# A change to a kernel

A Trainium2 kernel in Tile. Each change is traced through the code before it is run; then its result is given, and at the end why.

## The inputs

From the reference program:

~~~python
D_MODEL = 2048
BATCH = 1
SEQ = 512
DEPTH = 2
PLE_DIM = 256
FOX_HEADS = 16
FOX_HEAD_DIM = 64
FOX_W = FOX_HEADS * FOX_HEAD_DIM
Q_BLOCK = 128
RWKV_HEADS = 16
RWKV_HEAD_SIZE = 64
RWKV_W = RWKV_HEADS * RWKV_HEAD_SIZE
RWKV_DECAY_LORA = 64
RWKV_ICLR_LORA = 64
RWKV_SHIFT_COLS = 3 * RWKV_W + RWKV_DECAY_LORA + RWKV_ICLR_LORA
AB_COLS = 4 * FOX_W + FOX_HEADS + RWKV_SHIFT_COLS + RWKV_W
AB_OUT = FOX_W + RWKV_W
GMLP_W = D_MODEL
GMLP_GROUPS = 16
GMLP_GROUP_CH = GMLP_W // GMLP_GROUPS
GMLP_CHUNK = 128
C_COLS = 3 * GMLP_W
N_AB_LAYERS = (DEPTH + 1) // 2
N_C_LAYERS = DEPTH // 2
RMS_EPS = 1e-6
LN_EPS = 1e-5
RWKV_GN_EPS = 64e-5
kernel_name = 'hybrid_fox_rwkv7_gmlp_sandwich_ple'
_drawn_inputs = setup_inputs
def setup_inputs(seed: int = 0) -> dict:
    key = jax.random.key(seed)
    ks = iter(jax.random.split(key, 40))
    nrm = lambda shape, scale: scale * jax.random.normal(next(ks), shape, jnp.float32)
    uni = lambda shape, lo, hi: jax.random.uniform(next(ks), shape, jnp.float32, lo, hi)
    E, C = N_AB_LAYERS, N_C_LAYERS
    return {
        'x': nrm((BATCH, SEQ, D_MODEL), 1.0),
        'p': nrm((DEPTH, BATCH, SEQ, PLE_DIM), 1.0),
        'norm_pre': 1.0 + nrm((DEPTH, D_MODEL), 0.02),
        'norm_post': 1.0 + nrm((DEPTH, D_MODEL), 0.02),
        'ab_w_in': nrm((E, D_MODEL, AB_COLS), D_MODEL ** -0.5),
        'fox_f_bias': uni((E, FOX_HEADS), 1.0, 5.0),
        'rwkv_mu': uni((E, RWKV_SHIFT_COLS), 0.0, 1.0),
        'rwkv_w0': uni((E, RWKV_W), -6.0, 1.0),
        'rwkv_w2': nrm((E, RWKV_DECAY_LORA, RWKV_W), 0.1),
        'rwkv_a0': nrm((E, RWKV_W), 0.1),
        'rwkv_a2': nrm((E, RWKV_ICLR_LORA, RWKV_W), 0.1),
        'rwkv_k_k': 0.85 + nrm((E, RWKV_W), 0.05),
        'rwkv_k_a': 1.0 + nrm((E, RWKV_W), 0.05),
        'rwkv_r_k': nrm((E, RWKV_HEADS, RWKV_HEAD_SIZE), 0.1),
        'rwkv_ln_g': 1.0 + nrm((E, RWKV_W), 0.02),
        'rwkv_ln_b': nrm((E, RWKV_W), 0.02),
        'ab_w_out': nrm((E, AB_OUT, D_MODEL), AB_OUT ** -0.5),
        'c_w_in': nrm((C, D_MODEL, C_COLS), D_MODEL ** -0.5),
        'c_ln_g': 1.0 + nrm((C, GMLP_W), 0.02),
        'c_ln_b': nrm((C, GMLP_W), 0.02),
        'c_w_s': nrm((C, GMLP_GROUPS, GMLP_CHUNK, GMLP_CHUNK), GMLP_CHUNK ** -0.5),
        'c_b_s': 1.0 + nrm((C, GMLP_GROUPS, GMLP_CHUNK), 0.01),
        'c_w_out': nrm((C, GMLP_W, D_MODEL), GMLP_W ** -0.5),
        'ple_w_proj': nrm((DEPTH, PLE_DIM, D_MODEL), PLE_DIM ** -0.5),
        'ple_w_gate': nrm((DEPTH, D_MODEL, D_MODEL), D_MODEL ** -0.5),
    }
def setup_inputs(seed=0):
    import zlib
    import numpy as np
    out = dict(_drawn_inputs(seed))
    spreads = {}
    factors = {'norm_post': 3.005,
     'rwkv_ln_g': 3.903,
     'rwkv_ln_b': 3.858,
     'c_ln_g': 8.0,
     'c_ln_b': 8.0,
     'c_b_s': 8.0}
    for name, (base, spread) in spreads.items():
        noise = np.random.default_rng([zlib.crc32(name.encode()), seed]).standard_normal(out[name].shape)
        drawn = base * np.exp(spread * noise) if base else spread * noise
        out[name] = __import__('jax').numpy.asarray(drawn.astype(out[name].dtype))
    for name, factor in factors.items():
        out[name] = (out[name] * factor).astype(out[name].dtype)
    return out
~~~

## The kernel

This version passes the check below. Parts that the changes do not touch are left out, as marked.

~~~python
# ... lines 1 to 5 stand in the diff
from concourse.masks import make_identity
F32 = mybir.dt.float32
F32R = mybir.dt.float32r
AF = mybir.ActivationFunctionType
ALU = mybir.AluOpType
AX = mybir.AxisListType
PSUM = bass.MemoryType.PSUM
P = 128
T = 512
D = 2048
KT = D // P
HP = 100000
GC = 4
# ... lines 19 to 23 left out
LNSET = "natural_log_exp_and_others"
C_Q, C_K, C_V, C_FA, C_GA = 0, 1024, 2048, 3072, 3088
C_R, C_RK, C_RV, C_LO, C_GB = 4112, 5136, 6160, 7184, 7312
C_GATES = [C_GA + n * P for n in range(8)] + [C_GB + n * P for n in range(8)]
AHEAD = C_GATES[:2:-1] + [C_V + n * P for n in range(8)]
# ... lines 29 to 31 left out
even = lambda n, first, last: [WIN * (first + (last - first) * k / (n - 1)) for k in range(n)]
# ... lines 33 to 35 left out
PREP = even(11, 1.3, 1.78)
PREP1 = even(11, 0.0, 0.24)
OPS = even(4, 1.83, 1.97), even(4, 0.06, 0.28)
OPS1 = even(4, 0.27, 0.38), even(4, 0.42, 0.56)
HEAD = even(2, 0.03, 0.18), even(2, 0.4, 0.6)
HEAD1 = even(2, 0.41, 0.48), even(2, 0.6, 0.7)
TOKENS = [1.03 * WIN], [0.02 * WIN]
WARM = 12
BLOCKS = [slice(n, n + 32) for n in range(0, P, 32)]
# ... lines 45 to 51 stand in the diff
}
def f(ap):
    return ap.bitcast(F32)
class Net:
    def __init__(self, tc, ins, out):
        self.tc = tc
        self.nc = tc.nc
        self.i = ins
# ... lines 60 to 62 left out
    def nm(self, s):
        self.n += 1
        return f"{s}_{self.n}"
    def t(self, pool, shape, tag, dt=F32, bufs=None):
        if bufs is None:
            bufs = BUFS.get(tag)
        if bufs is None:
            return pool.tile(shape, dt, tag=tag, name=self.nm(tag))
        return pool.tile(shape, dt, tag=tag, name=self.nm(tag), bufs=bufs)
# ... lines 72 to 74 left out
    def constants(self, cp, sp):
        nc, i = self.nc, self.i
        self.ident = self.t(cp, [P, P], "ident")
        make_identity(nc, self.ident)
        self.ones = self.t(cp, [P, P], "ones")
        nc.vector.memset(self.ones, 1.0)
        self.epsc = self.t(cp, [P, 4], "epsc")
        for j, v in enumerate((RMS_EPS, LN_EPS, GN_EPS, 1.0)):
            nc.vector.memset(self.epsc[:, j : j + 1], v)
        self.cols = {}
    def columns(self, n, cp, sp, ps, tag):
# ... lines 86 to 102 left out
        pt = self.t(ps, [P, 512], tag)
        nc.tensor.transpose(pt[:, :rows], st[:rows, :], self.ident[:rows, :rows])
        ct = self.t(cp, [P, rows], f"col{rows}")
        nc.vector.tensor_copy(ct, pt[:, :rows])
        o = 0
        for name, r in grp:
            self.cols[name] = ct[:, o : o + r]
            o += r
    def stream(self, wap, c0, n, kts, gen):
        nc = self.nc
        per = 512 // n if n >= P else 4
        rawk = min(2 * per, len(kts))
        for r0 in range(0, len(kts), rawk):
            raw = self.t(self.wraw, [P, 1024], "raw")
            rv = raw[:, : rawk * n].rearrange("p (k c) -> p k c", c=n)
            k0 = kts[r0]
            nc.sync.dma_start(
                rv, wap[k0 * P : (k0 + rawk) * P, c0 : c0 + n].rearrange("(k p) c -> p k c", p=P)
            )
            for s in range(0, rawk, per):
                m = min(per, rawk - s)
# ... lines 124 to 139 stand in the diff
            self.beat()
        return acc
    def weave(self, side):
        for _, step in self.side:
            step()
        self.side, self.beats = list(side), 0
    def beat(self):
        self.beats += 1
        while self.side and self.side[0][0] <= self.beats:
            self.side.pop(0)[1]()
    def led(self, gen, nk, pre):
        for k in range(nk):
            if pre is not None:
                pre(k)
            yield next(gen)
    def dense_tm(self, wap, c0, n, xhi, xlo, ps, tag="mm", pre=None):
        nc = self.nc
        nk = KT if pre is not None else len(xhi)
        accs = [self.t(ps, [P, T], tag) for _ in range(4)]
        for k, hi, lo in self.led(self.stream(wap, c0, n, list(range(nk)), None), nk, pre):
            for m in range(4):
                xh = xhi[k][:, m * P : (m + 1) * P]
                xl = xlo[k][:, m * P : (m + 1) * P]
                nc.tensor.matmul(accs[m][:, :n], xh, hi, start=(k == 0), stop=False)
                nc.tensor.matmul(accs[m][:, :n], xh, lo, start=False, stop=False)
                nc.tensor.matmul(accs[m][:, :n], xl, hi, start=False, stop=(k == nk - 1))
        return accs
    def split(self, src, scale, hi, lo):
        nc = self.nc
        nc.scalar.activation(hi, src, AF.Copy, scale=scale)
        return nc.vector.scalar_tensor_tensor(lo, src, scale, f(hi), ALU.mult, ALU.subtract)
# ... lines 171 to 183 left out
        for pp in BLOCKS:
# ... lines 185 to 205 left out
        same = self.same = {}
# ... lines 207 to 221 left out
        nc, same = self.nc, self.same
# ... lines 223 to 229 left out
        hi = self.t(pool, [P, T], tag + "h", F32R)
        lo = self.t(pool, [P, T], tag + "l", F32R)
# ... lines 232 to 236 left out
        acc = self.t(ps, [P, T], "pp")
        for j, part in enumerate(parts):
            nc.tensor.matmul(acc, mat, part, start=(j == 0), stop=(j == 1))
        return acc
    def lora_w(self, pr, wp):
        nc = self.nc
        for q, name in enumerate(("rwkv_w2", "rwkv_a2")):
            src = self.t(wp, [P, P], f"w2a2{q}")
# ... lines 245 to 251 left out
        acc = self.t(ps, [P, T], "pp")
# ... lines 253 to 255 left out
    def ln_exp(self, x, src, pre, post, after=None):
# ... lines 257 to 270 left out
        nc.scalar.activation(out, acc, AF.Copy, scale=om)
# ... lines 272 to 274 left out
    def rwkv_prep(self, pr, st, wp, ps):
# ... lines 276 to 282 left out
        nc.scalar.activation(sg, pz, AF.Sigmoid, bias=col("rwkv_w0"))
# ... lines 284 to 286 left out
        last = nc.scalar.activation(a, pa, AF.Sigmoid, bias=col("rwkv_a0"))
# ... lines 288 to 329 left out
    def rwkv_ops(self, st, h, wp):
# ... lines 331 to 337 left out
        for q in range(2):
            pp = slice(q * 64, q * 64 + 64)
# ... lines 340 to 351 left out
    def rwkv_head(self, st, h, wp, ps):
# ... lines 353 to 358 left out
        AT, A32, off, flip = (x[:, h * GC : h * GC + GC] for x in st["hd"])
# ... lines 360 to 366 left out
        for n, pp in enumerate(BLOCKS):
# ... lines 368 to 402 left out
        for a, src in enumerate((slice(0, 64), slice(64, 128))):
# ... lines 404 to 409 left out
    def rwkv_inverse(self, st, wp, ps):
# ... lines 411 to 414 left out
        diag = [(pp, pp) for pp in BLOCKS]
# ... lines 416 to 450 left out
        for pp in BLOCKS:
# ... lines 452 to 496 left out
    def rwkv_fin(self, pr, st, wp, ps):
# ... lines 498 to 509 left out
        rs = self.t(wp, [P, T], "gn")
        self.ln_exp(rs, pv, dict(bias=self.epsc[:, 2:3]), -0.5)
# ... lines 512 to 520 left out
        nc.gpsimd.tensor_tensor(Yt, Yt, bv, ALU.add)
        nc.sync.dma_start(self.yd[pr], Yt)
        yield
    def rwkv_all(self, dense, first, wp, ps):
        nc, tc = self.nc, self.tc
        sts = {}
        def start(pr):
# ... lines 528 to 531 left out
            for c0, m, dst in ((C_RK, 8, st["k"]), (C_R, 0, st["r"]), (C_RV, 16, st["v"])):
                acc = first.pop(0) if first else dense(c0 + pr * P)
                with tc.high_priority(HP):
                    self.shifted(acc, m + pr, dst, wp)
        def ahead():
            c0 = AHEAD[len(self.ahead)]
            acc = dense(c0)
            y = self.t(self.wsp, [P, T], "wlo")
            nc.scalar.copy(y, acc)
            self.ahead[c0] = self.gd[len(self.ahead)]
            nc.sync.dma_start(self.ahead[c0], y)
        prep = lambda pr: self.rwkv_prep(pr, sts[pr], wp, ps)
        ops = lambda pr, h: self.rwkv_ops(sts[pr], h, wp)
        head = lambda pr, h: self.rwkv_head(sts[pr], h, wp, ps)
        tokens = lambda pr, h: self.rwkv_tokens(sts[pr], h, wp, ps)
        inverse = lambda pr: self.rwkv_inverse(sts[pr], wp, ps)
        chain = lambda pr, h: self.rwkv_chain(sts[pr], h, wp, ps)
        fin = lambda pr: self.rwkv_fin(pr, sts[pr], wp, ps)
# ... lines 550 to 556 stand in the diff
            lead.append((at, lambda gen=gen: [0 for _ in gen]))
        self.weave(lead)
        start(1)
        for _ in range(EARLY[0]):
            ahead()
        todo = []
        def put(pr, n, step):
            todo.append((1 + 2 * WIN * pr + n, step))
        def run(pr, make, *args_places):
            *args, places = args_places
            gen = []
            def step():
                if not gen:
                    gen.append(make(*args))
                next(gen[0], None)
            for n in places:
                put(pr, n, step)
            put(pr, places[-1], lambda: [0 for _ in gen[0]])
# ... lines 575 to 579 left out
        for pr in range(8):
# ... lines 581 to 584 left out
            if pr > 0:
                run(pr, fin, pr - 1, FIN)
            if pr < 7:
                if pr == 0:
                    run(pr, prep, 1, PREP1)
                    run(pr, ops, 1, 0, OPS1[0])
                run(pr, ops, pr + 1, 1, OPS[1] if pr else OPS1[1])
                for h in range(NG):
                    run(pr, head, pr + 1, h, (HEAD if pr else HEAD1)[h])
                run(pr, inverse, pr + 1, STAGE)
                run(pr, tokens, pr + 1, 0, TOKENS[0])
            if pr < 6:
                run(pr, prep, pr + 2, PREP)
                run(pr, ops, pr + 2, 0, OPS[0])
        self.weave(sorted(todo, key=lambda x: x[0]))
        for pr, n in enumerate(BESIDE):
            if pr < 6:
# ... lines 602 to 612 stand in the diff
        raw = self.t(self.wraw, [P, 1024], "raw")[:, : KT * H].rearrange("p (k c) -> p k c", c=H)
        nc.sync.dma_start(raw, W[:, C_FA : C_FA + H].rearrange("(k p) c -> p k c", p=P))
        parts = []
        for k in (slice(0, KT // 2), slice(KT // 2, KT)):
            both = self.t(self.wsp, [P, 512], "whi", F32R)[:, : KT // 2 * 3 * H]
            v = both.rearrange("p (k a c) -> p k a c", a=3, c=H)
            with self.tc.high_priority(self.wpri):
                for j in range(2):
                    nc.scalar.copy(v[:, :, j], raw[:, k])
                nc.vector.tensor_tensor(v[:, :, 2], raw[:, k], f(v[:, :, 0]), ALU.subtract)
            parts += [both[:, j * 3 * H : (j + 1) * 3 * H] for j in range(KT // 2)]
        acc = self.t(ps, [P, T], "mm")
        for k in range(KT):
            nc.tensor.matmul(acc[0 : 3 * H], parts[k], xhi[k], start=(k == 0), stop=(k == KT - 1))
            if k < KT - 1:
                nc.tensor.matmul(acc[0:H], parts[k][:, 0:H], xlo[k], start=False, stop=False)
            if k == KT - 2:
                nc.tensor.matmul(acc[0:H], parts[k + 1][:, 0:H], xlo[k + 1], start=False, stop=False)
        fb = self.t(cp, [H, 1], "fb")
        nc.sync.dma_start(fb, i["fox_f_bias"].rearrange("a h -> h a"))
        z = self.t(wp, [P, T], "s")[0:H]
        nc.vector.tensor_copy(z, acc[0:H])
        nc.vector.tensor_tensor(z, z, acc[2 * H : 3 * H], ALU.add)
        e = self.t(wp, [P, T], "bt")[0:H]
        nc.scalar.activation(e, z, AF.Abs, bias=fb)
        nc.scalar.activation(e, e, AF.Exp, scale=-1.0)
        nc.scalar.activation(e, e, AF.Ln, bias=self.epsc[0:H, 3:4])
        nc.vector.tensor_scalar(z, z, fb, 0.0, ALU.add, ALU.min)
        nc.vector.tensor_tensor(z, z, e, ALU.subtract)
        one = self.t(wp, [P, T], "vt2")[0:H]
# ... lines 643 to 659 stand in the diff
        for q, own in enumerate(halves):
            nc.scalar.copy(Q[q][own], acc[own])
            nc.vector.tensor_tensor(Q[q][halves[1 - q]], acc[own], f(Q[q][own]), ALU.subtract)
        acc = ak()
        for q, own in enumerate(halves):
            for pp in halves:
                nc.scalar.copy(KH[q][pp], acc[own])
            for pp in halves:
                nc.vector.tensor_tensor(KL[q][pp], acc[own], f(KH[q][own]), ALU.subtract)
        vT = self.t(wp, [P, T], "vT")
        if cols[2] in self.ahead:
            nc.sync.dma_start(vT, self.ahead[cols[2]])
        else:
            nc.scalar.copy(vT, av())
        def tokens():
            pv = self.t(ps, [P, 4, P], self.tm())
            for m in range(4):
                nc.tensor.transpose(pv[:, m, :], vT[:, m * P : (m + 1) * P], self.ident)
            for q in range(2):
                v4 = V[q].rearrange("p (m t) -> p m t", t=P)
                src = pv[:, :, q * 64 : q * 64 + 64]
                nc.scalar.copy(v4[:, :, 0:64], src)
                nc.vector.tensor_tensor(v4[:, :, 64:128], src, f(v4[:, :, 0:64]), ALU.subtract)
        return (Q, KH, KL, V), tokens
    def fox_pair(self, pr, ld, y, scale, wp, ps):
        ld, tokens = ld
        GAP, FS, FT, FV, FW = (n * scale for n in FOX)
        side = [(FW, tokens)]
        for q, head in enumerate(zip(*ld)):
            st = {}
            for b in range(4):
                n = 4 * q + b
                side.append((GAP * n + FS, lambda st=st, b=b, q=q, head=head: self.fox_scores(2 * pr + q, b, st, head, wp, ps)))
                side.append((GAP * n + FT, lambda st=st, b=b: self.fox_probs(b, st, wp, ps)))
            side.append((GAP * n + FV, lambda st=st, q=q, head=head: self.fox_values(q, st, head, y, ps)))
        return sorted(side, key=lambda x: x[0])
    def fox_scores(self, h, b, st, head, wp, ps):
        nc = self.nc
        Q, KH, KL, _ = head
# ... lines 699 to 702 left out
        W = (b + 1) * P
# ... lines 704 to 724 left out
    def fox_probs(self, b, st, wp, ps):
        nc = self.nc
        s, W = st["s", b], (b + 1) * P
        pt = self.t(ps, [P, T], self.tm())
# ... lines 729 to 731 left out
        hi, lo = (x[:, 0 : b + 1, b, :] for x in st["PT"])
# ... lines 733 to 747 left out
    def row_rstd(self, acc, dst, after):
        n = acc.shape[0]
        self.ln_exp(dst, acc, dict(bias=self.epsc[0:n, 0:1], scale=1.0 / D), -0.5, after)
    def ple_x(self, layer, dp, ps):
# ... lines 752 to 755 left out
        for j in range(2):
            pt = self.t(ps, [P, T], "mm")
            for m in range(4):
                nc.tensor.transpose(pt[:, m * P : (m + 1) * P], pt_in[:, m, j * P : (j + 1) * P], self.ident)
            hi = self.t(dp, [P, T], f"phi{j}", F32R)
            lo = self.t(dp, [P, T], f"plo{j}", F32R)
            nc.scalar.copy(hi, pt)
            nc.vector.tensor_tensor(lo, pt, f(hi), ALU.subtract)
            his.append(hi)
            los.append(lo)
        return his, los
    def slot(self, kind, n, dt=F32R):
        pool = self.xp if kind == "xl" else self.ya
        return self.t(pool, [P, T], f"{kind}{n}", dt)
# ... lines 770 to 773 left out
    def x_pair(self, n):
        return self.xh(n), self.slot("xl", n)
    def finish(self, src, hi, lo):
        nc = self.nc
        nc.scalar.copy(hi, src)
        nc.vector.tensor_tensor(lo, src, f(hi), ALU.subtract)
    def gated(self, n, t, wp, tag, place):
        g = self.t(wp, [P, T], tag)
        self.nc.vector.tensor_tensor(g, self.y[n], t, ALU.mult)
# ... lines 783 to 795 stand in the diff
                    nc.tensor.matmul(accs[j], hi[:, js], xhi[k], start=(k == 0), stop=False)
                    nc.tensor.matmul(accs[j], hi[:, js], xlo[k], start=False, stop=False)
                    nc.tensor.matmul(accs[j], lo[:, js], xhi[k], start=False, stop=(k == nk - 1))
# ... lines 799 to 810 stand in the diff
            early(n)
        next(filler)
        with tc.high_priority(HP):
            pt = self.t(ps, [P, T], "mm")
            nc.tensor.matmul(pt, self.ones, accq, start=True, stop=True)
            self.row_rstd(pt, self.rstdB, last)
# ... lines 817 to 824 stand in the diff
            out[0].append(hi)
            out[1].append(lo)
        return update
    def run(self):
        tc = self.tc
        with ExitStack() as ctx:
            pool = lambda name, bufs: ctx.enter_context(tc.tile_pool(name=name, bufs=bufs))
# ... lines 832 to 838 stand in the diff
            self.fd = self.t(dp, [16, T], "fd")
# ... lines 840 to 846 stand in the diff
    def rest(self, cp):
        nc, tc, i = self.nc, self.tc, self.i
        npre, npost = self.cols["norm_pre"], self.cols["norm_post"]
        with ExitStack() as ctx:
# ... lines 851 to 863 stand in the diff
                    for n, acc in self.dense_all(i["ple_w_proj"][0], 0, self.pops, ps, 4):
                        pj.append(self.slot("yh", n, F32))
                        nc.scalar.copy(pj[n], acc)
                        if n == 3:
# ... lines 868 to 874 stand in the diff
                sg = self.t(wp, [P, T], "sg")
                after = nc.scalar.activation(sg, acc, AF.Sigmoid)
                nc.vector.tensor_tensor(sg, sg, pj[n], ALU.mult)
                nc.vector.tensor_tensor(h[n], h[n], sg, ALU.add)
                accq = self.add_sq(accq, h[n], n, wp)
                hi, lo = self.slot("yh", n), self.slot("yl", n)
                self.split(h[n], npre[:, 16 + n : 17 + n], hi, lo)
                cops[0].append(hi)
                cops[1].append(lo)
            yops = self.layer_c(cp, cops, accq, after, wp, ps)
            with ExitStack() as c2:
                pp = c2.enter_context(tc.tile_pool(name="pp1", bufs=1))
                pj, ops = [], ([], [])
                def early(n):
                    if n == 8:
                        self.pops = self.ple_x(1, pp, ps)
                def filler():
                    phi, plo = self.pops
                    for g in range(4):
                        accs = self.dense_tm(i["ple_w_proj"][1], g * T, T, phi, plo, ps)
                        for m in range(4):
                            pj.append(self.slot("yh", g * 4 + m, F32))
                            nc.scalar.copy(pj[-1], accs[m])
                        if g == 0:
                            yield
                update = self.post_norm(
                    i["c_w_out"][0], npost[:, 16:32], yops, "yl", h, ops,
                    wp, ps, early, filler(),
                )
                res = [None] * KT
                def tokens(g):
                    for m in range(4):
                        pt = self.t(ps, [P, T], "mm")
# ... lines 908 to 913 left out
                for c0, n in [(g * T, T) for g in range(3)] + [(3 * T + c, T // 2) for c in (0, T // 2)]:
# ... lines 915 to 917 left out
                    accs = self.dense_tm(i["ple_w_gate"][1], c0, n, *ops, ps, pre=None if g else update)
# ... lines 919 to 927 left out
    def add_sq(self, accq, src, n, wp):
# ... lines 929 to 935 left out
        eng = nc.vector if n == KT - 1 else nc.gpsimd
        eng.tensor_tensor(accq, accq, sq, ALU.add)
        return accq
    def layer_c(self, cp, ops, accq, after, wp, ps):
        nc, tc, i = self.nc, self.tc, self.i
        W = i["c_w_in"][0]
        xhi, xlo = ops
        first = self.dense_tm(W, D, T, xhi, xlo, ps)
        pt = self.t(ps, [P, T], "mm")
        nc.tensor.matmul(pt, self.ones, accq, start=True, stop=True)
# ... lines 946 to 952 left out
        with ExitStack() as c2:
            vp = c2.enter_context(tc.tile_pool(name="vp", bufs=1))
            st = self.t(vp, [P, 4, 4, 6], "bst")
            for g in range(4):
                accs = self.dense_tm(W, D + g * T, T, xhi, xlo, ps) if g else first
                self.xh(4 * g, F32)
                v.append(self.xhb)
                for m in range(4):
                    vs = v[g][:, m, :]
                    last = nc.scalar.activation(vs, accs[m], AF.Gelu, scale=rc[:, m, 0:1])
# ... lines 963 to 975 left out
            for g in range(KT):
# ... lines 977 to 984 left out
                row = lambda j: bc[:, j : j + 1, :].broadcast_to([P, 4, P])
# ... lines 986 to 1005 left out
                def mix(g=g, u=u, w2=w2, vh=vh, vl=vl, bs=row(2)[:, 0:2]):
                    y.append(self.slot("xl", g, F32))
                    y3 = y[g].rearrange("p (m t) -> p m t", t=P)
                    for m in (0, 2):
# ... lines 1010 to 1017 left out
                        nc.vector.tensor_tensor(ym, pm[:, :, 0], bs, ALU.add)
                        nc.vector.tensor_tensor(ym, ym, pm[:, :, 1], ALU.add)
                    nc.gpsimd.tensor_tensor(y[g], y[g], u, ALU.mult)
            yops, self.y = ([], []), y
            for n in range(KT):
                acc = self.dense_fm(W, 2 * D + n * P, xhi, xlo, ps)
# ... lines 1024 to 1026 left out
                nc.vector.tensor_tensor(t, acc, self.rstdB, ALU.mult)
                nc.scalar.activation(t, t, AF.Silu)
                hi, lo = self.gated(n, t, wp, "sq", self.x_pair)
                yops[0].append(hi)
                yops[1].append(lo)
        return yops
    def enter(self, W, xhi, xlo, rc, xs, cp, ps):
        nc, tc, i = self.nc, self.tc, self.i
        with tc.high_priority(9 * HP):
            self.constants(cp, xs)
            first = nc.scalar.preload_act_table_set(LNSET)
        xt = [self.t(xs, [P, D], f"xt{m}", bufs=1) for m in range(4)]
        with tc.high_priority(8 * HP):
            for m in range(3):
                nc.sync.dma_start(xt[m], i["x"][0, m * P : (m + 1) * P, :])
            idle = self.t(ps, [P, T], "pp")
            for _ in range(WARM):
                nc.tensor.matmul(idle[:, :P], self.ones, self.ones, start=True, stop=True)
            self.columns(0, cp, xs, ps, "mm")
            nc.sync.dma_start(xt[3], i["x"][0, 3 * P : T, :])
# ... lines 1047 to 1080 stand in the diff
            hi, lo = (self.t(xs, [P, D], f"xt{m}", F32R, bufs=1) for m in range(2))
            for q in range(4):
                nc.sync.dma_start(
                    raw[:, q, :].rearrange("p (k c) -> p k c", c=P),
                    W[4 * q * P : (4 * q + 4) * P, c0 : c0 + P].rearrange("(k p) c -> p k c", p=P),
# ... lines 1086 to 1127 stand in the diff
        self.wpri, self.weng = WPRI, nc.vector
        return accs
    def layer_ab(self, cp, pool):
        nc, tc, i = self.nc, self.tc, self.i
        W = i["ab_w_in"][0]
        psA = tc.tile_pool(name="psA", bufs=2, space=PSUM)
        ps = psA.__enter__()
        xhi, xlo = [], []
        dense = lambda c0: self.dense_fm(W, c0, xhi, xlo, ps)
        with ExitStack() as ctx:
            rc = ctx.enter_context(tc.tile_pool(name="rc", bufs=1))
            with tc.tile_pool(name="xs", bufs=2) as xs:
                lo, *first = self.enter(W, xhi, xlo, rc, xs, cp, ps)
            rw = ctx.enter_context(tc.tile_pool(name="rw", bufs=1))
            LO = self.t(rw, [P, T], "a")
            self.shifted(lo, 24, LO, rw)
            nc.scalar.activation(LO[0:64], LO[0:64], AF.Tanh)
            self.LOp = [self.t(rc, [P, T], f"LOp{q}", F32R) for q in range(2)]
            for q, tl in enumerate(self.LOp):
                own, oth = (slice(x * 64, x * 64 + 64) for x in (q, 1 - q))
                nc.scalar.copy(tl[own], LO[own])
                nc.vector.tensor_tensor(tl[oth], LO[own], f(tl[own]), ALU.subtract)
            self.rwkv_all(dense, first, rw, ps)
        self.weng = nc.vector
        self.ya = pool("ya", 1)
        for n in range(16):
            self.y[n] = self.slot("yl", n, F32)
# ... lines 1155 to 1178 stand in the diff
    "rwkv_a0", "rwkv_a2", "rwkv_k_k", "rwkv_k_a", "rwkv_r_k", "rwkv_ln_g", "rwkv_ln_b", "ab_w_out",
    "c_w_in", "c_ln_g", "c_ln_b", "c_w_s", "c_b_s", "c_w_out", "ple_w_proj", "ple_w_gate",
]
def kernel(**inputs):
    import numpy as _np
    import concourse.bacc as _bacc
    from concourse.bass_utils import run_bass_kernel_spmd as _run
    nc = _bacc.Bacc("TRN2", target_bir_lowering=False, num_devices=1)
    arrays, args = {}, {}
    for name in _INS:
        a = _np.ascontiguousarray(inputs[name])
        arrays[f"in_{name}_dram"] = a
        args[name] = nc.dram_tensor(
            f"in_{name}_dram", a.shape, mybir.dt.from_np(a.dtype), kind="ExternalInput"
        ).ap()
    out = nc.dram_tensor("out_0_dram", (1, T, D), F32, kind="ExternalOutput").ap()
    with tile.TileContext(nc) as tc:
        Net(tc, args, out).run()
    r = _run(nc, [arrays], core_ids=[0])
    return r.results[0]["out_0_dram"]
~~~

## The check

Each version is built for the chip and then run in the instruction-level simulator with its race detector on. The run must end, and the outputs must be finite and agree with the reference within bounds. A version can fail by a data race, a semaphore race, a deadlock, NaN or inf, wrong values, a read of memory that it has not written, or a refusal by the build. The simulator fills memory that was never written with NaN and refuses most reads of bytes that still belong to an earlier tile. Tile gives a tile its slot at its first write; tiles of one tag take their slots in the order in which the code first writes them, while other ready work may be reordered; a deadlock over slots is found when the kernel is built. The race detector takes semaphore waits and drains, with what follows from them, as order. Queue order serves between TensorE's matmuls and transposes, except in the row-tile case below; on another engine it does not order a compute instruction's write after an earlier compute instruction's read, whatever the distance. It also counts as data races, when nothing orders them, two engines on one PSUM bank and 32-partition quadrant, reads included; two matmuls from different row tiles of one tiling mode into one bank and quadrant; and two Pool instructions in which different Q7 cores both read or both write the same 16 partitions, the cores being counted from each operand's start partition. A wait on an engine's compute instruction covers its earlier compute instructions. Most reads of SBUF or PSUM bytes last written under another tensor's name are refused, padding included.

## Change 1, to the kernel above

~~~diff
--- before.py
+++ after.py
@@ -1,5 +1,5 @@
 import math
-from contextlib import ExitStack
+from contextlib import ExitStack, nullcontext
 import concourse.bass as bass
 import concourse.tile as tile
 from concourse import mybir
@@ -45,7 +45,7 @@
 WPRI = HP + HP // 2
 CPRI = 60
 SPRI = 80
-FOX = 5, 2, 8.25, 12.5, 3
+FOX = 5, 4, 11.5, 15.5, 5
 BUFS = {
     "r": 2, "k": 2, "v": 3, "rkb": 3, "Pd": 1, "PC": 3, "GR": 4, "AM": 1, "BKt": 2, "SV": 2,
     "UV": 2, "pp": 1, "g": 1, "Bs": 2, "AT": 1, "X": 1, "R": 1, "T": 1, "Yt": 2, "tm0": 1, "tm1": 1,
@@ -124,16 +124,18 @@
                 hi = self.t(self.wsp, [P, 512], "whi", F32R)
                 lo = self.t(self.wsp, [P, 512], "wlo", F32R)
                 src = raw[:, s * n : (s + m) * n]
-                with self.tc.high_priority(self.wpri):
+                with self.tc.high_priority(self.wpri), self.behind():
                     nc.scalar.copy(hi[:, : m * n], src)
                     self.weng.tensor_tensor(lo[:, : m * n], src, f(hi[:, : m * n]), ALU.subtract)
                 for j in range(m):
                     yield r0 + s + j, hi[:, j * n : (j + 1) * n], lo[:, j * n : (j + 1) * n]
-    def dense_fm(self, wap, c0, xhi, xlo, ps):
+    def behind(self):
+        return self.tc.issue_after(self.gate_ins) if self.gate_ins else nullcontext()
+    def dense_fm(self, wap, c0, xhi, xlo, ps, kts=None):
         nc = self.nc
         nk = len(xhi)
         acc = self.t(ps, [P, T], "mm")
-        for k, hi, lo in self.stream(wap, c0, P, list(range(nk)), None):
+        for k, hi, lo in self.stream(wap, c0, P, kts or list(range(nk)), None):
             nc.tensor.matmul(acc, hi, xhi[k], start=(k == 0), stop=False)
             nc.tensor.matmul(acc, hi, xlo[k], start=False, stop=False)
             nc.tensor.matmul(acc, lo, xhi[k], start=False, stop=(k == nk - 1))
@@ -550,7 +552,7 @@
         start(0)
         lead, at = [], 0.5
         gens = prep(0), ops(0, 0), ops(0, 1), head(0, 0), head(0, 1), inverse(0), tokens(0, 0)
-        for gen, n, pace in zip(gens, (11, 4, 4, 2, 2, 10, 1), (1.5, 1.2, 1.2, 2, 2, 2.6, 2)):
+        for gen, n, pace in zip(gens, (11, 4, 4, 2, 2, 10, 1), (1.3, 1, 1, 3.5, 3.5, 2.4, 2)):
             for _ in range(n):
                 lead.append((at, lambda gen=gen: next(gen, None)))
                 at += pace
@@ -602,11 +604,11 @@
                 start(pr + 2)
             for _ in range(n):
                 ahead()
-        self.weave([])
-        with tc.high_priority(HP):
-            list(fin(7))
+        end = fin(7)
+        self.weave([(2 + 3.5 * j, lambda: next(end, None)) for j in range(8)])
         for _ in range(EARLY[1]):
             ahead()
+        self.weave([])
     def fox_setup(self, W, xhi, xlo, cp, wp, ps):
         nc, i = self.nc, self.i
         H = 16
@@ -643,17 +645,19 @@
         nc.vector.memset(one, 1.0)
         c = self.t(wp, [P, T], "vT")[0:H]
         nc.vector.tensor_tensor_scan(c, one, z, 0.0, ALU.mult, ALU.add)
+        yield
         pt = self.t(ps, [P, 4, H], self.tm())
         for m in range(4):
             nc.tensor.transpose(pt[:, m, :], c[:, m * P : (m + 1) * P], self.ident[0:H, 0:H])
         self.c8 = self.t(cp, [P, 4, H], "c8")
         nc.vector.tensor_scalar(self.c8, pt, 8.0, None, ALU.mult)
-        nc.vector.tensor_scalar(z, c, -8.0, None, ALU.mult)
+        self.fox_ready = nc.vector.tensor_scalar(z, c, -8.0, None, ALU.mult)
         nc.sync.dma_start(self.fd, z)
+        yield
     def fox_load(self, pr, cols, dense, wp, ps):
         nc = self.nc
         aq, ak, av = [lambda c=c: dense(c) for c in cols]
-        place = lambda j: self.slot("yh", pr % 2 * 8 + j)
+        place = lambda j: self.slot("yh", (1 - pr % 2) * 8 + j)
         Q, KH, KL, V = ([place(2 * j + q) for q in range(2)] for j in range(4))
         halves = [slice(0, 64), slice(64, 128)]
         acc = aq()
@@ -783,13 +787,13 @@
         hi, lo = place(n)
         self.finish(g, hi, lo)
         return hi, lo
-    def dense_all(self, wap, c0, ops, ps, wide=1, pre=None):
+    def dense_all(self, wap, c0, ops, ps, wide=1, pre=None, kts=None):
         nc = self.nc
         xhi, xlo = ops
         nk = KT if pre is not None else len(xhi)
         for g in range(wide):
             accs = [self.t(ps, [P, T], "mm") for _ in range(4)]
-            src = self.stream(wap, c0 + g * T, T, list(range(nk)), None)
+            src = self.stream(wap, c0 + g * T, T, kts or list(range(nk)), None)
             for k, hi, lo in self.led(src, nk, None if g else pre):
                 for j in range(4):
                     js = slice(j * P, (j + 1) * P)
@@ -799,12 +803,12 @@
             for j in range(4):
                 yield g * 4 + j, accs[j]
         for n in range(4 * wide, KT):
-            yield n, self.dense_fm(wap, c0 + n * P, xhi, xlo, ps)
-    def post_norm(self, wap, gname, ops, place, h, out, wp, ps, early, filler):
+            yield n, self.dense_fm(wap, c0 + n * P, xhi, xlo, ps, kts)
+    def post_norm(self, wap, gname, ops, place, h, out, wp, ps, early, filler, kts=None):
         nc, tc = self.nc, self.tc
         gcol = lambda n: gname[:, n : n + 1]
         accq, y2 = None, []
-        for n, acc in self.dense_all(wap, 0, ops, ps, 3):
+        for n, acc in self.dense_all(wap, 0, ops, ps, 3, None, kts):
             accq = self.add_sq(accq, acc, n, wp)
             y2.append(self.slot(place, n, F32))
             last = nc.scalar.activation(y2[n], acc, AF.Copy, scale=gcol(n))
@@ -817,8 +821,7 @@
         for _ in filler:
             pass
         def update(n):
-            eng = nc.gpsimd if n % 2 else nc.vector
-            eng.tensor_tensor(y2[n], y2[n], self.rstdB, ALU.mult)
+            nc.vector.tensor_tensor(y2[n], y2[n], self.rstdB, ALU.mult)
             nc.vector.tensor_tensor(h[n], h[n], y2[n], ALU.add)
             hi, lo = self.x_pair(n)
             self.finish(h[n], hi, lo)
@@ -832,7 +835,6 @@
             cp, xp = pool("cp", 1), pool("xp", 1)
             self.wraw, self.wsp = pool("wraw", 2), pool("wsp", 4)
             self.xp = xp
-            self.rstdB = self.t(cp, [P, T], "rstdB")
             dp = ctx.enter_context(tc.tile_pool(name="dp", bufs=1, space=bass.MemoryType.DRAM))
             self.yd = [self.t(dp, [P, T], f"yd{n}") for n in range(8)]
             self.gd = [self.t(dp, [P, T], f"gd{n}") for n in range(len(AHEAD))]
@@ -840,7 +842,7 @@
             self.xd = self.t(dp, [P, KT, T], "xd")
             self.ahead = {}
             self.weng = tc.nc.vector
-            self.side, self.beats = [], 0
+            self.side, self.beats, self.gate_ins = [], 0, None
             self.y = [None] * 16
             self.layer_ab(cp, pool)
             self.rest(cp)
@@ -851,13 +853,13 @@
             pool = lambda name, bufs, **k: ctx.enter_context(tc.tile_pool(name=name, bufs=bufs, **k))
             ps = pool("psB", 8, space=PSUM)
             hp, wp = pool("hp", 1), pool("wp", 2)
+            self.rstdB = self.t(cp, [P, T], "rstdB")
             h = [self.t(hp, [P, T], f"h{n}") for n in range(KT)]
-            for n in range(KT):
-                nc.sync.dma_start(h[n], self.xd[:, n, :])
             with ExitStack() as c2:
                 pp = c2.enter_context(tc.tile_pool(name="pp0", bufs=1))
                 pj, ops = [], ([], [])
                 def early(n):
+                    nc.sync.dma_start(h[n], self.xd[:, n, :])
                     if n == 8:
                         self.pops = self.ple_x(0, pp, ps)
                 def filler():
@@ -868,7 +870,7 @@
                             yield
                 update = self.post_norm(
                     i["ab_w_out"][0], npost[:, 0:16], self.yops, "xl", h, ops,
-                    wp, ps, early, filler(),
+                    wp, ps, early, filler(), self.ykts,
                 )
             accq, cops = None, ([], [])
             for n, acc in self.dense_all(i["ple_w_gate"][0], 0, ops, ps, 3, update):
@@ -1047,34 +1049,82 @@
         gpre = self.cols["norm_pre"]
         H = D // 2
         xT = self.t(xs, [P, KT, T], "xT", bufs=1)
+        rB = self.t(xs, [P, T], "rB", bufs=1)
         ss, rs = self.t(xs, [P, 4, 2], "ss"), self.t(xs, [P, 4], "rs")
-        with tc.high_priority(4 * HP), tc.issue_after(first.ins):
-            pr = self.t(ps, [P, T], "pp")
-            for m in range(4):
-                ms = slice(m * P, (m + 1) * P)
-                with tc.high_priority(HP):
-                    junk = self.t(xs, [P, H], "junk", bufs=1)
-                    nc.scalar.activation(junk, xt[m][:, 0:H], AF.Square, accum_out=ss[:, m, 0:1])
-                    junk = self.t(xs, [P, H], "junkv", bufs=1)
-                    nc.vector.tensor_tensor_reduce(
-                        junk, xt[m][:, H:D], xt[m][:, H:D], 1.0, 0.0, ALU.mult, ALU.add, ss[:, m, 1:2]
-                    )
-                    nc.vector.tensor_tensor(ss[:, m, 0:1], ss[:, m, 0:1], ss[:, m, 1:2], ALU.add)
-                    self.row_rstd(ss[:, m, 0:1], rs[:, m : m + 1], None)
-                    diag = self.t(xs, [P, P], "diag", bufs=1)
-                    nc.vector.tensor_scalar(diag, self.ident, rs[:, m : m + 1], None, ALU.mult)
-                for q in range(4):
-                    pt = self.t(ps, [P, T], ("tm0", "tm1", "ch", "g")[q])
-                    for e in range(4):
-                        k = 4 * q + e
-                        nc.tensor.transpose(
-                            pt[:, e * P : (e + 1) * P], xt[m][:, k * P : (k + 1) * P], self.ident
-                        )
-                    eng = nc.vector.tensor_copy if q % 2 else nc.scalar.copy
-                    eng(xT[:, 4 * q : 4 * q + 4, ms], pt.rearrange("p (e t) -> p e t", t=P))
-                nc.tensor.matmul(pr[:, ms], self.ones, diag, start=True, stop=True)
-            rB = self.t(xs, [P, T], "rB", bufs=1)
-            nc.scalar.copy(rB, pr)
+        last = {}
+        def turn(eng, op, *args, **kw):
+            with ExitStack() as c:
+                if eng in last:
+                    c.enter_context(tc.issue_after(last[eng].ins))
+                last[eng] = op(*args, **kw)
+        def squares(m):
+            junk = self.t(xs, [P, H], "junk", bufs=1)
+            turn("act", nc.scalar.activation, junk, xt[m][:, 0:H], AF.Square, accum_out=ss[:, m, 0:1])
+            junk = self.t(xs, [P, H], "junkv", bufs=1)
+            turn(
+                "dve", nc.vector.tensor_tensor_reduce,
+                junk, xt[m][:, H:D], xt[m][:, H:D], 1.0, 0.0, ALU.mult, ALU.add, ss[:, m, 1:2],
+            )
+            turn("dve", nc.vector.tensor_tensor, ss[:, m, 0:1], ss[:, m, 0:1], ss[:, m, 1:2], ALU.add)
+        def rstd(m):
+            r = rs[:, m : m + 1]
+            turn("act", nc.scalar.activation, r, ss[:, m, 0:1], AF.Ln, bias=self.epsc[:, 0:1], scale=1.0 / D)
+            turn("act", nc.scalar.activation, r, r, AF.Exp, scale=-0.5)
+        def diagonal(m):
+            diag.append(self.t(xs, [P, P], "diag"))
+            turn("dve", nc.vector.tensor_scalar, diag[m], self.ident, rs[:, m : m + 1], None, ALU.mult)
+        def row(m):
+            turn("pe", nc.tensor.matmul, pr[:, m * P : (m + 1) * P], self.ones, diag[m], start=True, stop=True)
+        def flip(m):
+            for q in range(4):
+                pts[m, q] = pt = self.t(ps, [P, T], ("tm0", "tm1", "ch", "g")[q])
+                for e in range(4):
+                    k = 4 * q + e
+                    turn("pe", nc.tensor.transpose, pt[:, e * P : (e + 1) * P], xt[m][:, k * P : (k + 1) * P], self.ident)
+        def out(m, q):
+            op = ("act", nc.scalar.copy), ("dve", nc.vector.tensor_copy)
+            src = pts.pop((m, q)).rearrange("p (e t) -> p e t", t=P)
+            turn(*op[q % 2], xT[:, 4 * q : 4 * q + 4, m * P : (m + 1) * P], src)
+        pts, diag, pr = {}, [], self.t(ps, [P, T], "pp")
+        last["act"] = first
+        with tc.high_priority(4 * HP):
+            squares(0)
+            flip(0)
+            rstd(0)
+            out(0, 0)
+            out(0, 1)
+            squares(1)
+            diagonal(0)
+            out(0, 2)
+            out(0, 3)
+            rstd(1)
+            flip(1)
+            out(1, 0)
+            out(1, 1)
+            diagonal(1)
+            squares(2)
+            out(1, 2)
+            out(1, 3)
+            rstd(2)
+            row(0)
+            row(1)
+            flip(2)
+            squares(3)
+            diagonal(2)
+            out(2, 0)
+            out(2, 1)
+            rstd(3)
+            diagonal(3)
+            out(2, 2)
+            out(2, 3)
+            row(2)
+            flip(3)
+            row(3)
+            out(3, 0)
+            turn("act", nc.scalar.copy, rB, pr)
+            out(3, 1)
+            out(3, 2)
+            out(3, 3)
         self.wpri, self.weng = 0, nc.vector
         def whole(c0):
             raw = self.t(self.xp, [P, 4, T], "xh3", F32)
@@ -1086,42 +1136,45 @@
                 )
             def parts(q):
                 s = slice(q * T, (q + 1) * T)
-                nc.scalar.copy(hi[:, s], raw[:, q])
-                nc.vector.tensor_tensor(lo[:, s], raw[:, q], f(hi[:, s]), ALU.subtract)
+                with self.behind():
+                    nc.scalar.copy(hi[:, s], raw[:, q])
+                    nc.vector.tensor_tensor(lo[:, s], raw[:, q], f(hi[:, s]), ALU.subtract)
             parts(0)
             for k in range(KT):
                 if k % 4 == 1 and k < 12:
                     parts(k // 4 + 1)
                 ks = slice(k * P, (k + 1) * P)
                 yield k, hi[:, ks], lo[:, ks]
+        def pre(k):
+            xn = self.t(xs, [P, H], ("junk", "junkv")[k % 2], bufs=1)[:, :T]
+            scaled = nc.vector.tensor_tensor(xn, xT[:, k, :], rB, ALU.mult)
+            hi, lo = self.x_pair(k)
+            end = self.split(xn, gpre[:, k : k + 1], hi, lo)
+            xhi.append(hi)
+            xlo.append(lo)
+            return scaled, end
+        accs = [self.t(ps, [P, T], tag) for tag in ("ch", "ch", "pp")]
+        with tc.high_priority(4 * HP):
+            xn, _ = pre(0)
         srcs = [self.stream(W, c0, P, list(range(KT)), None) for c0 in (C_LO, C_RK)] + [whole(C_R)]
+        self.gate_ins = xn.ins
         with tc.high_priority(3 * HP):
             heads = [next(src) for src in srcs]
-        def pre(k):
-            xn = self.t(xs, [P, H], ("junk", "junkv")[k % 2], bufs=1)[:, :T]
-            eng = nc.vector
-            eng.tensor_tensor(xn, xT[:, k, :], rB, ALU.mult)
-            hi, lo = self.x_pair(k)
-            last = self.split(xn, gpre[:, k : k + 1], hi, lo)
-            xhi.append(hi)
-            xlo.append(lo)
-            return last
-        accs = [self.t(ps, [P, T], tag) for tag in ("mm", "mm", "ch")]
-        with tc.high_priority(4 * HP):
-            pre(0)
+        self.gate_ins = None
         for j in range(KT):
             if j + 1 < KT:
-                last = pre(j + 1)
+                _, end = pre(j + 1)
             for q, acc in enumerate(accs):
                 k, hi, lo = next(srcs[q]) if j else heads[q]
                 nc.tensor.matmul(acc, hi, xhi[k], start=(k == 0), stop=False)
                 nc.tensor.matmul(acc, hi, xlo[k], start=False, stop=False)
-                nc.tensor.matmul(acc, lo, xhi[k], start=False, stop=(k == KT - 1))
+                mm = nc.tensor.matmul(acc, lo, xhi[k], start=False, stop=(k == KT - 1))
             if j == 9:
-                with tc.issue_after(last.ins):
+                with tc.issue_after(mm.ins):
                     self.columns(1, cp, xs, ps, "tm0")
+                with tc.issue_after(end.ins):
                     self.rwkv_consts(rc, xs)
-        with tc.issue_after(last.ins):
+        with tc.issue_after(end.ins):
             self.levels(rc)
         for q in range(4):
             nc.sync.dma_start(self.xd[:, 4 * q : 4 * q + 4, :], xT[:, 4 * q : 4 * q + 4, :])
@@ -1155,24 +1208,49 @@
             if n >= 8:
                 nc.sync.dma_start(self.y[n], self.yd[n - 8])
         with tc.tile_pool(name="fc", bufs=1) as fc, tc.tile_pool(name="fw", bufs=2) as fw:
-            self.fox_setup(W, xhi, xlo, fc, fw, ps)
+            setup = self.fox_setup(W, xhi, xlo, fc, fw, ps)
+            next(setup)
+            self.weave([(14, lambda: next(setup))])
+            self.ykts = [*range(8, 16), *range(8)]
+            gz = {}
+            def load(n):
+                gz[n] = self.t(fw, [P, T], "gz")
+                nc.sync.dma_start(gz[n], self.ahead[C_GATES[n]])
+            def gate(n):
+                z, th = gz.pop(n), self.t(fw, [P, T], "th")
+                with tc.issue_after(self.fox_ready.ins):
+                    nc.scalar.activation(th, z, AF.Tanh, scale=0.5)
+                nc.vector.scalar_tensor_tensor(self.y[n], z, 0.5, self.y[n], ALU.mult, ALU.mult)
+                nc.vector.scalar_tensor_tensor(self.y[n], th, 1.0, self.y[n], ALU.add, ALU.mult)
+            def operand(n):
+                hi = self.slot("yh", n)
+                lo = self.slot("yl", (n - 1) % 16) if self.yops[0] else self.t(cp, [P, T], "rstdB", F32R)
+                self.finish(self.y[n], hi, lo)
+                for part, ops in zip((hi, lo), self.yops):
+                    ops.append(part)
+            self.yops = ([], [])
+            turn = [], [8, 9, 10], [11, 12, 13], [14, 15], [], [3], [4], [5, 6]
             for pr in range(8):
                 cols = [c + pr * P for c in (C_Q, C_K, C_V)]
                 ld = self.fox_load(pr, cols, dense, fw, ps)
-                left = 3 if pr == 7 else sum(c + P not in self.ahead for c in cols)
-                self.weave(self.fox_pair(pr, ld, self.y[pr], left / 3, fw, ps))
-            self.yops = ([], [])
-            for n in range(16):
-                t = self.t(fw, [P, T], "vT")
-                if C_GATES[n] in self.ahead:
-                    nc.sync.dma_start(t, self.ahead[C_GATES[n]])
-                    nc.scalar.activation(t, t, AF.Silu)
-                else:
-                    nc.scalar.activation(t, dense(C_GATES[n]), AF.Silu)
-                hi, lo = self.gated(n, t, fw, "vt2", lambda n: (self.slot("yh", n), self.slot("yl", n)))
-                self.yops[0].append(hi)
-                self.yops[1].append(lo)
+                left = 2 if pr == 7 else sum(c + P not in self.ahead for c in cols)
+                side = self.fox_pair(pr, ld, self.y[pr], left / 3, fw, ps)
+                for j, n in enumerate(turn[pr]):
+                    side += [(1 + 9 * j, lambda n=n: load(n)), (8 + 9 * j, lambda n=n: gate(n))]
+                if pr == 7:
+                    side += [(4 + 3 * j, lambda n=n: operand(n)) for j, n in enumerate(range(8, 16))]
+                self.weave(sorted(side, key=lambda x: x[0]))
+            load(7)
+            for n in range(3):
+                acc = dense(C_GATES[n])
+                gz[n] = self.t(fw, [P, T], "vT")
+                with tc.high_priority(HP):
+                    nc.scalar.copy(gz[n], acc)
+                gate(n)
             self.weave([])
+            gate(7)
+            for n in range(8):
+                operand(n)
         psA.__exit__(None, None, None)
 _INS = [
     "x", "p", "norm_pre", "norm_post", "ab_w_in", "fox_f_bias", "rwkv_mu", "rwkv_w0", "rwkv_w2",
~~~

### Trace

1. Hunks in order.
- `nullcontext` is imported. `FOX` goes from `5, 2, 8.25, 12.5, 3` to `5, 4, 11.5, 15.5, 5`.
- `stream` gains `behind()`. `dense_fm`, `dense_all` and `post_norm` gain `kts`.
- Lead paces change. `fin(7)` is woven in eight steps.
- `fox_setup` becomes a two-yield generator. `fox_load` swaps its `yh` halves.
- `update`'s multiply and add are all VectorE. `rstdB` is made in `rest`, and `h[n]` is loaded in `early(n)`.
- `enter` is hand-ordered with `turn`: `diag` has two slots, and the accumulators use PSUM tags `ch, ch, pp`.
- Gates run beside the fox pairs (new tags `gz`, `th`). `operand` fills `yops` in order 8..15, 0..7, with low parts one `yl` slot behind.

2. Can the `turn` chains in `enter` form a cycle with the slots? Each NoSync edge points to the previous instruction on the same engine.
- PE: flip0, flip1, row0, row1, flip2, row2, flip3, row3.
- DVE: squares0, out(0,1), squares1, diagonal0, out(0,3), out(1,1), diagonal1, squares2, out(1,3), squares3, diagonal2, out(2,1), diagonal3, out(2,3), out(3,1), out(3,3).
- ACT: squares0, rstd0, out(0,0), squares1, out(0,2), rstd1, out(1,0), squares2, out(1,2), rstd2, squares3, out(2,0), rstd3, out(2,2), out(3,0), the `rB` copy, out(3,2).

First trip: flip1 needs the single slots `tm0`, `tm1` and `g`, freed by out(0,0), out(0,1) and out(0,3), none of which needs flip1. Middle trip: row1 needs diagonal1, which needs rstd1, which follows out(0,2) only. diagonal2 takes the `diag` slot of row0, and row0 follows flip1. Last trip: flip3 follows row2 and needs out(2,3). That follows diagonal3, which needs rstd3 and the slot of row1; both lie earlier. `rB` needs row3, which needs flip3 but not out(3,x). Every arrow points backwards, so there is no cycle.

3. Does `pr` hold correct data? `idle` held `pp` before it. The four rows use `start=True` on disjoint columns of one bank. The Trainium skill's PSUM page says a first matmul clears bits, not data, so earlier columns survive. ACT reads only afterwards, in the `rB` copy.

4. Do the new accumulator tags fit? `ch` is absent from `BUFS`, so it takes the two slots of `psA`; `pp` has one. accs[0] and accs[1] follow the last flip tiles on `ch`, and accs[2] follows `pr`. `lo, *first` go to `shifted`: `lo` at once, then `first.pop(0)` inside `start(0)`, before any `prep(0)` step can write `pp`. `columns(1, ..., "tm0")` follows out(3,0). Each tag's writers come in code order.

5. Is `xh3` still safe? `whole` loads `raw` there and reads it through parts(3), made at k=9. `pre(12)` is written at j=11, after that. The `hi` and `lo` in `xt0` and `xt1` follow flip1 and the squares. `gate_ins` is an edge from the VectorE halves to the `xn` multiply, which itself needs `xT`, `rB` and the `junk` slot of squares(3). It is reset to None before the loop and initialised in `run`. Nothing circular.

6. Is `fin(7)` run to its end? Old code: `list(fin(7))`. New code: eight `next(end, None)`, then `self.weave([])`, which flushes any of the eight still left. The visible tail is the `yd[pr]` store and one `yield`. The yields in lines 498 to 520 are left out, so whether eight suffice cannot be counted. Nothing printed shows a ninth, so this stays an open risk.

7. Does `fox_setup` publish `c8` and `fd` before use? Step one runs by `next(setup)`. Step two sits at beat 14; each `dense` gives 16 beats, so it falls inside the first `aq()`. `fox_scores` is woven only after `fox_load(0)`. `self.fox_ready` is set in the same step, and the first `gate` comes in pr 1. The two-slot `vT` allows `c` beside the new `vT`.

8. Does the new `FOX` change the order of steps? Scores fall at 5n+4 and probs at 5n+11.5; scores n+2 at 5n+14 follow probs n, so two `s` tiles live, as the two-slot pool gives. Values q=0 come at 30.5, before probs n=4 at 31.5. Tokens at 5 come before them. The last values, at 50.5 times `left / 3`, overrun the next pair's 16 × `left` beats and are flushed by the next `weave`, after `fox_load(pr+1)`. That load writes the opposite `yh` half, whose pr-1 users were flushed earlier.

9. Are gates reading finished `y`? Gate 3 is in pr 5, 4 in pr 6, 5 and 6 in pr 7. y[6] is completed by the flush when pr 7's side is installed. Gate 7 follows `self.weave([])`. The arithmetic is 0.5·z·y·(tanh(z/2)+1), which equals SiLU(z)·y. `issue_after(self.fox_ready.ins)` names a VectorE instruction around a ScalarE one, so it adds nothing, and correctness does not lean on it. Whether `ahead` reaches all 13 gates depends on `EARLY` and `BESIDE`, which are left out; the V columns following in `AHEAD` suggest so.

10. `gz` has two slots, but `load(7)` is traced before loads 5 and 6. Tile 7 stays live to the end; 5 takes the other slot, and 6 comes after gate 5 has freed it. Slots come from a free pool, so 6 need not await 7.

11. Do `operand` slots collide? For n=8, `hi` is yh8, whose pr 6 user is flushed; pr 7 occupies yh0..7. `lo` is the `rstdB` tile. n=9 uses yl8, after y[8] was read; n=0 uses yl15; n=7 uses yl6. `operand(0)` follows the final flush. All 16 append in the order of `ykts`.

12. Does `kts` match? Width 512: `rawk=2`, so k0 is 8, 10, ..., 14, 0, ..., 6. Width 128: k0 is 8, then 0. Yielded positions index `yops` directly. The new `rstdB` tile in `rest` is first written in `row_rstd`, after every matmul that reads the old one, and those matmuls do not need it.

13. Space: `gz` and `th` add 8 KiB in `fw`, and `diag` adds 512 bytes. The total is not formable from the printed lines.

14. No printed line yields a failure. Remaining risks are the yield count in `fin`, space and the `ahead` count. The riskiest new access is the low part written to `yl(n-1)`; `operand` running in order after `finish(self.y[n-1])` closes it. A pass is expected.

Verdict before the run: it passes the check (chance of passing: 81 in 100).

### Result

The version passed the check. It also gave the right result on a Trainium2 chip.

## Why change 1 passed

A near version deadlocked:

~~~text
DeadlockException: Deadlock detected!
Tile yl3_2611_12778 (needed by I-12780, InstTensorTensor from kernel.py::783) is waiting for a slot of tag 'yl3' of pool 'ya' (bufs=1); all of that tag's slots are held by yl3_1665_9236.
Tile gz_2538_12480 (needed by I-12481, InstTensorCopy from kernel.py::1247) is waiting for a slot of tag 'gz' of pool 'fw' (bufs=2); all of that tag's slots are held by gz_2468_12259, gz_2510_12393.
Tile yl2_2609_12774 (needed by I-12776, InstTensorTensor from kernel.py::783) is waiting for a slot of tag 'yl2' of pool 'ya' (bufs=1); all of that tag's slots are held by yl2_1664_9235.
[cut]
~~~

From that version to this one:

~~~diff
--- before.py
+++ after.py
@@ -1169,8 +1169,9 @@
                 nc.tensor.matmul(acc, hi, xhi[k], start=(k == 0), stop=False)
                 nc.tensor.matmul(acc, hi, xlo[k], start=False, stop=False)
-                nc.tensor.matmul(acc, lo, xhi[k], start=False, stop=(k == KT - 1))
+                mm = nc.tensor.matmul(acc, lo, xhi[k], start=False, stop=(k == KT - 1))
             if j == 9:
+                with tc.issue_after(mm.ins):
+                    self.columns(1, cp, xs, ps, "tm0")
                 with tc.issue_after(end.ins):
-                    self.columns(1, cp, xs, ps, "tm0")
                     self.rwkv_consts(rc, xs)
         with tc.issue_after(end.ins):
@@ -1243,5 +1244,5 @@
             for n in range(3):
                 acc = dense(C_GATES[n])
-                gz[n] = self.t(fw, [P, T], "gz")
+                gz[n] = self.t(fw, [P, T], "vT")
                 with tc.high_priority(HP):
                     nc.scalar.copy(gz[n], acc)
~~~

The easiest place to break is the last gate loop. `load(7)` is traced first; then, inside the first `dense`, `load(5)` runs at beat 1 and `load(6)` at beat 10. Gate 6 waits for beat 17, in the second `dense`. Gate 0 is therefore traced before gate 6.

With gate 0's tile tagged "gz", both of that tag's slots were held when its copy came: likely by gz 7 and gz 6, after gate 5 had freed its own. The message gives the tag, `bufs=2` and both holders, but not which gates they serve. Gz 6 is freed by gate 6, which must write a `th` tile. Tiles of one tag are first written in code order, so that `th` follows gate 0's `th`, which reads the tile still waiting for gz 6. That closes a cycle. The yl2 and yl3 waits in the message are likely consequences: operands 3 and 4 wait on gates that cannot run.

`gz[n] = self.t(fw, [P, T], "vT")` breaks the cycle. Gate 0 takes a slot of the two-slot "vT", whose pair 7 tile is read by `tokens` at beat 4 (5 × 2/3), so gate 0 runs and gate 6 follows. The deciding rule, slots in first-write order per tag, comes from the check's text; the cycle itself is read from the code. The passing version also gave the right result on a chip.

The trace in hindsight. No step decided it on the real risk: step 10 followed gz 7, 5 and 6 correctly but stopped before gates 0 to 2, and never asked why those use "vT" or that gate 0's `th` precedes gate 6's.

Step 2 has one false phrase: rstd1 "follows out(0,2) only". Its `Ln` also reads `ss` from `squares(1)`, whose last add is on VectorE; diagonal1 likewise follows out(1,1). All are traced earlier, so the absence of a cycle stands.

Steps 6, 9 and 13 rested on left-out lines. The pass settles them for this version: the eight steps of `fin(7)` did not spoil the output, the gates found in `self.ahead` were enough, and the space fits.

To carry over. When woven steps and straight code share two tags, list the first writes of each tag in traced order, beat by beat, and check that no tile waits for a slot whose release needs a later tile of the other tag.
